# A change to a kernel

A Trainium2 kernel in Tile. Each change is traced through the code before it is run; then its result is given, and at the end why.

## The inputs

From the reference program:

~~~python
D_MODEL = 2048
BATCH = 1
SEQ = 256
DEPTH = 2
CHUNK = 64
N_META = 16
DN_ALPHA = (2 * DEPTH) ** 0.25
DN_BETA = (8 * DEPTH) ** -0.25
LN_EPS = 1e-5
RMS_EPS = 1e-6
S5_WIDTH = D_MODEL // 2
S5_GROUP = 16
S5_GROUPS = S5_WIDTH // S5_GROUP
S5_STATE = 64
MLA_HEADS = D_MODEL // 256
MLA_NOPE = 128
MLA_ROPE = 64
MLA_V = 128
MLA_Q_RANK = D_MODEL // 4
MLA_KV_RANK = D_MODEL // 8
ROPE_BASE = 10000.0
Q_BLOCK = 128
L0_IN = S5_WIDTH + MLA_Q_RANK + MLA_KV_RANK + MLA_ROPE
L0_MIX = S5_WIDTH + MLA_HEADS * MLA_V
SSD_INNER = 2 * D_MODEL
SSD_HEAD_DIM = 64
SSD_HEADS = SSD_INNER // SSD_HEAD_DIM
SSD_GROUPS = 8
SSD_HPG = SSD_HEADS // SSD_GROUPS
SSD_STATE = 128
SSD_CONV = 4
SSD_BLOCK = 128
SSD_CONV_DIM = SSD_INNER + 2 * SSD_GROUPS * SSD_STATE
L1_IN = SSD_INNER + SSD_CONV_DIM + SSD_HEADS
FFN_HIDDEN = -(-(8 * D_MODEL) // (3 * 256)) * 256
kernel_name = "hybrid_s5_mla_ssd_deepnorm_encoder"
_first_inputs = setup_inputs
_narrow_inputs = setup_inputs
~~~

The reference program's inputs, by name, type and shape:

~~~text
x: float32 [1, 256, 2048]
meta_tokens: float32 [16, 2048]
l0_w_in: float32 [2048, 1856]
l0_s5_log_dt: float32 [64]
l0_s5_a_re: float32 [64, 64]
l0_s5_a_im: float32 [64, 64]
l0_s5_b_re: float32 [64, 64, 16]
l0_s5_b_im: float32 [64, 64, 16]
l0_s5_c_re: float32 [64, 16, 64]
l0_s5_c_im: float32 [64, 16, 64]
l0_s5_d: float32 [1024]
l0_s5_w_glu: float32 [1024, 1024]
l0_mla_q_norm: float32 [512]
l0_mla_w_uq: float32 [512, 1536]
l0_mla_kv_norm: float32 [256]
l0_mla_w_ukv: float32 [256, 2048]
l0_w_out: float32 [2048, 2048]
l0_ln1_g: float32 [2048]
l0_ln1_b: float32 [2048]
l0_ffn_w_gate: float32 [2048, 5632]
l0_ffn_w_up: float32 [2048, 5632]
l0_ffn_w_down: float32 [5632, 2048]
l0_ln2_g: float32 [2048]
l0_ln2_b: float32 [2048]
l1_w_in: float32 [2048, 10304]
l1_conv_w: float32 [4, 6144]
l1_conv_b: float32 [6144]
l1_dt_bias: float32 [64]
l1_a_log: float32 [64]
l1_d: float32 [64]
l1_norm_g: float32 [4096]
l1_w_out: float32 [4096, 2048]
l1_ln1_g: float32 [2048]
l1_ln1_b: float32 [2048]
l1_ffn_w_gate: float32 [2048, 5632]
l1_ffn_w_up: float32 [2048, 5632]
l1_ffn_w_down: float32 [5632, 2048]
l1_ln2_g: float32 [2048]
l1_ln2_b: float32 [2048]
~~~

## The kernel

This version passes the check below. Parts that the changes do not touch are left out, as marked.

~~~python
import math
import numpy as np
import concourse.bass as bass
import concourse.tile as tile
from concourse import mybir
F32 = mybir.dt.float32
F32R = mybir.dt.float32r
I32 = mybir.dt.int32
AF = mybir.ActivationFunctionType
ALU = mybir.AluOpType
AX = mybir.AxisListType
PSUM = bass.MemoryType.PSUM
DRAM = bass.MemoryType.DRAM
P = 128
N = 272
NM = 16
NS = 256
D = 2048
DT = 16
KC = 8
ALPHA = 4.0 ** 0.25
LN_EPS = 1e-5
RMS_EPS = 1e-6
SCALE = 192.0 ** -0.5
NHT = 44
HH = 22
def seq_rows(ms, ks, first=0):
    s = [(m, k) for k in ks for m in ms[:first]]
    for m in ms[first:]:
        s += [(m, k) for k in ks]
    return s
KS = list(range(8, 16)) + list(range(8))
PRE = (3, 1, 1, 1, 1, 1, 2)
NPRE = sum(PRE)
def seq_pre(ms, ks):
    s, i = [], 0
    for n in PRE:
        s += [(m, k) for k in ks for m in ms[i:i + n]]
        i += n
    return s + seq_rows(ms[i:], ks)
SEQ = {
# ... lines 42 to 68 left out
VEC = {}
# ... lines 70 to 77 left out
NVEC = _c
class Trunk:
    def __init__(self, tc, A, out, dbg=None):
        self.tc, self.nc, self.A, self.out = tc, tc.nc, A, out
        self.dbg = dbg or {}
        self.uid = 0
    def dump(self, key, ap):
        if key in self.dbg:
            self.nc.sync.dma_start(self.dbg[key], ap)
    def weights(self, name):
        nc, src = self.nc, self.A["w_" + name]
        cache = {}
        def get(i):
            c = i // KC
            if c not in cache:
                cache.clear()
                st = self.wst.tile([P, KC * P], F32, tag="st", name=f"st_{name}_{c}")
# ... lines 95 to 98 left out
                hi = self.whl.tile([P, KC * P], F32R, tag="hi", name=f"hi_{name}_{c}")
                lo = self.whl.tile([P, KC * P], F32R, tag="lo", name=f"lo_{name}_{c}")
# ... lines 101 to 109 left out
    def linear(self, name, rhs, evac, n, pre=None, wide=False):
        nc = self.nc
        seq = SEQ[name]
        before = set(list(dict.fromkeys(m for m, _ in seq))[:NPRE]) if pre else set()
# ... lines 114 to 120 left out
        for i, (m, k) in enumerate(seq):
# ... lines 122 to 127 left out
            if m not in ps:
                ps[m] = self.turn[0].tile([P, 512], F32, tag="mm", name=f"mm_{name}_{m}")
# ... lines 130 to 140 left out
            if wide and nn == NS:
                nc.tensor.matmul(ps[m].rearrange("p (a b) -> p a b", a=2), lhsT=wh, rhs=x2, start=st, stop=False)
                nc.tensor.matmul(o, lhsT=wl, rhs=xh, start=False, stop=left[m] == 0)
            else:
                nc.tensor.matmul(o, lhsT=wh, rhs=xh, start=st, stop=False)
                nc.tensor.matmul(o, lhsT=wh, rhs=xl, start=False, stop=False)
                nc.tensor.matmul(o, lhsT=wl, rhs=xh, start=False, stop=left[m] == 0)
            if left[m] == 0:
                t = ps.pop(m)
# ... lines 150 to 152 left out
                if m not in before:
                    evac(m, o)
                    continue
                done.append((m, o))
                if len(done) < groups[0]:
                    continue
# ... lines 159 to 168 left out
    def merged(self, t, p, q):
        if q is None:
            return p
        self.nc.scalar.copy(t, q)
        self.nc.vector.tensor_tensor(t, t, p, op=ALU.add)
        return t
    def split(self, hi, lo, src):
        self.nc.scalar.copy(hi, src)
        self.nc.vector.tensor_tensor(lo, src, hi, op=ALU.subtract)
    @staticmethod
    def tok(n):
        return (68, 4) if n == N else (128, 2)
    def colsum(self, o, terms, ones, n):
        nc = self.nc
        tn, nt = self.tok(n)
        for i in range(nt):
            for j, t in enumerate(terms):
                last = nc.tensor.matmul(o[:, i:i + 1], lhsT=t[:, tn * i:tn * i + tn], rhs=ones[:, 0:1],
                                        start=j == 0, stop=j == len(terms) - 1)
        return last
    def spread(self, pool, ps, r, n):
        nc = self.nc
        tn, nt = self.tok(n)
        d = pool.tile([P, N], F32, tag="diag", bufs=1, name="diag")[:tn, :n]
        nc.vector.tensor_tensor(d.rearrange("p (a b) -> p a b", b=tn),
                                self.ident[:tn, :tn].unsqueeze(1).to_broadcast([tn, nt, tn]),
                                r.unsqueeze(2).to_broadcast([tn, nt, tn]), op=ALU.mult)
        o = ps.tile([P, 512], F32, tag="s", name="spread")[:, :n]
        nc.tensor.matmul(o, lhsT=self.ones[:tn, :], rhs=d, start=True, stop=True)
        return o
    def rsqrt(self, pool, v, n, act, e=None):
        nc = self.nc
        tn, nt = self.tok(n)
        r = pool.tile([P, 4], F32, tag="rs_r", bufs=2, name="rs_r")[:tn, :nt]
        t = pool.tile([P, 4], F32, tag="rs_t", bufs=2, name="rs_t")[:tn, :nt]
# ... lines 204 to 209 left out
        for _ in range(3 if e is not None else 0):
# ... lines 211 to 214 left out
        for _ in range(0 if e is not None else 1 if act else 3):
# ... lines 216 to 219 left out
    def rms(self, pool, ps, sq, w, n, e=None):
        nc = self.nc
        tn, nt = self.tok(n)
        c = ps.tile([P, 512], F32, tag="s", name="rms_c")[:tn, :nt]
        self.colsum(c, sq, self.ones, n)
        v = pool.tile([P, 4], F32, tag="rs_v", bufs=2, name="rs_v")[:tn, :nt]
        nc.vector.tensor_scalar(v, c, 1.0 / w, RMS_EPS, op0=ALU.mult, op1=ALU.add)
        return self.spread(pool, ps, self.rsqrt(pool, v, n, False, e), n)
    def vec(self, name, i):
        o, w = VEC[name]
        return self.vecs[:, o + i:o + i + 1]
    def ln_begin(self, pool, ps, xs, g=None, b=None, hx=None, late=0, tag=None):
        n = xs[0].shape[-1]
        if hx is not None:
            for j, v in ((N, g), (N + 1, b)):
                v = self.vecs[:, VEC[v][0]:VEC[v][0] + DT]
                self.split(hx[:, :, 0, j], hx[:, :, 1, j], v)
        return dict(pool=pool, ps=ps, xs=xs, n=n, g=g, b=b, hx=hx, late=late, tag=tag)
    def ln_pre(self, st, i):
        nc, x, g = self.nc, st["xs"][i], self.vec(st["g"], i)
        hi, lo = (st["hx"][:, i, c, N - st["n"]:N] for c in range(2))
        nc.scalar.activation(hi, x, AF.Identity, scale=g)
        nc.vector.scalar_tensor_tensor(lo, x, g, hi, op0=ALU.mult, op1=ALU.subtract)
    def ln_fix(self, st, t, p):
        nc, n = self.nc, st["n"]
        w = p.shape[-1] - 2
        c = self.res.tile([P, 2], F32, tag="ln_wc", bufs=4, name="ln_wc")
        nc.scalar.copy(c, p[:, w:w + 2])
        nc.vector.tensor_tensor(t[:, :w], p[:, :w], st["r"][:, n - w:n], op=ALU.mult)
        nc.vector.scalar_tensor_tensor(t[:, :w], st["nm"][:, n - w:n], c[:, 0:1], t[:, :w], op0=ALU.mult, op1=ALU.add)
        nc.scalar.activation(t[:, :w], t[:, :w], AF.Identity, bias=c[:, 1:2])
        return t[:, :w]
# ... lines 252 to 274 left out
    def ln_sums(self, st, i, x):
        nc, pool, n, xs = self.nc, st["pool"], st["n"], st["xs"]
        if i == 0:
            kp = st["ps"].tile([P, 512], F32, tag="s", name="ln_kp")[:, :n]
            nc.tensor.matmul(kp, lhsT=self.ones_first, rhs=x, start=True, stop=True)
            for key in ("k", "s1", "s2"):
                tag, bufs = st["tag"] or ("ln_" + key, 1)
                st[key] = pool.tile([P, N], F32, tag=tag, bufs=bufs, name="ln_" + key)[:, :n]
            if st["hx"] is None:
                st["m3"] = st["ps"].tile([P, 512], F32, tag="s", name="lo_m3")[0:3, :NS]
            nc.scalar.copy(st["k"], kp)
            nc.vector.tensor_tensor(x, x, st["k"], op=ALU.subtract)
            nc.scalar.activation(st["s2"], x, AF.Square)
            return
        q = pool.tile([P, N], F32, tag="ln_q", bufs=3, name="ln_q")[:, :n]
# ... lines 290 to 293 left out
        if i < DT - 2 or st["hx"] is not None:
            (nc.vector if i % 2 else nc.gpsimd).tensor_tensor(st["s1"], xs[0] if i == 1 else st["s1"], x, op=ALU.add)
            nc.gpsimd.tensor_tensor(st["s2"], st["s2"], q, op=ALU.add)
        tn, nt = self.tok(n)
        if st["hx"] is not None:
            if i == DT - 1:
                st["c"] = st["ps"].tile([P, 512], F32, tag="s", name="ln_c")[:tn, :16]
                st["mb"] = st["ps"].tile([P, 512], F32, tag="s", name="ln_mb")[:, :n]
                self.colsum(st["c"][:, 0:nt], [st["s1"]], self.ones_model, n)
                self.colsum(st["c"][:, 8:8 + nt], [st["s2"]], self.ones_model, n)
                nc.tensor.matmul(st["mb"], lhsT=self.ones_model, rhs=st["s1"], start=True, stop=True)
            return
        if i < DT - 2:
# ... lines 307 to 309 left out
        if i == DT - 2:
            st["c"] = st["ps"].tile([P, 512], F32, tag="s", name="ln_c")
        last = i == DT - 1
        o = 16 if last else 0
        c1, c2 = st["c"][:tn, o:o + nt], st["c"][:tn, o + 8:o + 8 + nt]
        a, b = ([x], [q]) if last else ([st["s1"], x], [st["s2"], q])
        self.colsum(c1, a, self.ones_model, n)
        self.colsum(c2, b, self.ones_model, n)
        for j, t in enumerate(a):
            nc.tensor.matmul(st["m3"], lhsT=self.ones_model[:, 0:3], rhs=t, start=not last and j == 0, stop=last)
        if last:
            st["b1"], st["b2"] = c1, c2
        else:
            st["a"] = pool.tile([P, 16], F32, name="ln_a")[:tn]
            nc.scalar.copy(st["a"][:, 0:nt], c1)
            nc.scalar.copy(st["a"][:, 8:8 + nt], c2)
            nc.scalar.activation(pool.tile([P, 1], F32, name="ln_pre"), st["a"][:, 8:9], AF.Sqrt)
    def ln_end(self, st):
        nc, pool, n = self.nc, st["pool"], st["n"]
        tn, nt = self.tok(n)
        sq = pool.tile([P, 4], F32, tag="rs_s", name="ln_sq")[:tn, :nt]
        v = pool.tile([P, 4], F32, tag="rs_v", bufs=2, name="ln_v")[:tn, :nt]
        if st["hx"] is None:
            mu = pool.tile([P, 4], F32, tag="rs_m", name="ln_mu")[:tn, :nt]
            nc.vector.tensor_tensor(mu, st["b1"], st["a"][:, 0:nt], op=ALU.add)
            nc.vector.tensor_tensor(sq, mu, mu, op=ALU.mult)
            nc.vector.tensor_tensor(sq, st["a"][:, 8:8 + nt], sq, op=ALU.subtract)
            nc.vector.scalar_tensor_tensor(v, st["b2"], LN_EPS, sq, op0=ALU.add, op1=ALU.add)
            st["r"] = self.rsqrt(pool, v, n, True)
            return
        nc.scalar.activation(sq, st["c"][:, 0:nt], AF.Square)
        nc.vector.scalar_tensor_tensor(v, st["c"][:, 8:8 + nt], LN_EPS, sq, op0=ALU.add, op1=ALU.subtract)
        r = self.rsqrt(pool, v, n, False)
        rb = self.spread(pool, st["ps"], r, n)
        st["r"] = self.res.tile([P, N], F32, tag="ln_r", name="ln_r")[:, :n]
        st["nm"] = self.res.tile([P, N], F32, tag="ln_nm", name="ln_nm")[:, :n]
        nc.scalar.copy(st["r"], rb)
        nc.vector.scalar_tensor_tensor(st["nm"], st["mb"], -1.0, st["r"], op0=ALU.mult, op1=ALU.mult)
    def ln_apply(self, st, i):
        nc, n, x = self.nc, st["n"], st["xs"][i]
        nc.vector.tensor_tensor(x, x, st["r"], op=ALU.mult)
        nc.vector.tensor_tensor(x, x, st["nm"], op=ALU.add)
        nc.scalar.activation(x, x, AF.Identity, bias=self.vec(st["b"], i), scale=self.vec(st["g"], i))
    def out_begin(self, pool):
        nc = self.nc
        b = pool.tile([P, D], F32, name="lo_b")
        nc.sync.dma_start(b, self.A["ln_last"][1].partition_broadcast(P))
        sel = pool.tile([3, 4], F32, name="lo_sel")
        for j, c in ((0, 1), (2, 2)):
            nc.vector.tensor_scalar(sel[:, j:j + 1], self.ident[0:3, c:c + 1], -1.0 if c == 1 else 1.0, None,
                                    op0=ALU.mult)
            nc.vector.tensor_scalar(sel[:, j + 1:j + 2], self.ident[0:3, c:c + 1], 2.0 if c == 1 else -2.0,
                                    -1.0 if c == 1 else 1.0, op0=ALU.mult, op1=ALU.add)
        g3 = pool.tile([3, D], F32R, name="lo_g")
        for q in range(4):
            f = slice(512 * q, 512 * q + 512)
            w = pool.tile([3, 512], F32, tag="lo_w", bufs=1, name="lo_w")
            wh = pool.tile([3, 512], F32R, tag="lo_wh", bufs=1, name="lo_wh")
            nc.sync.dma_start(w, self.A["ln_last"][0, f].partition_broadcast(3))
            self.parts(g3[:, f], w, wh, sel[:, 2:4])
        return dict(b=b, sel=sel, g=g3, tp=[])
    def parts(self, o, w, wh, sel):
        self.nc.scalar.activation(wh, w, AF.Identity, scale=sel[:, 1:2])
        self.nc.vector.scalar_tensor_tensor(o, w, sel[:, 0:1], wh, op0=ALU.mult, op1=ALU.add)
    def out_scale(self, st, i):
        x, e = st["xs"][i], st["ends"]
        if i == DT - 1:
            e["last"] = st["pool"].tile([P, NS], F32, name="lo_x")
            self.nc.scalar.activation(e["last"], x, AF.Identity, scale=self.vec(st["g"], i))
            return
        self.nc.scalar.activation(x, x, AF.Identity, scale=self.vec(st["g"], i))
    def out_tp(self, st, i, late=False):
        nc, e = self.nc, st["ends"]
        for j in range(8):
            q, h = j // 2, j % 2
            if j == len(e["tp"]):
                if 4 * q + 1 > i or (j > 1 and not late) or (j > 4 and i < DT - 1) or (j > 5 and i < DT):
                    return
                if 1 < j < 6:
                    tp = self.turn[0].tile([P, 512], F32, tag="mm", name="ln_tp")
                    self.turn = self.turn[1:] + self.turn[:1]
                else:
                    tp = st["ps"].tile([P, 512], F32, tag="s", name="ln_tp")
                e["tp"].append([tp, 0])
            t = e["tp"][j]
            while t[1] < 4 and 4 * q + t[1] <= i:
                k = 4 * q + t[1]
                x = e["last"] if k == DT - 1 else st["xs"][k]
                nc.tensor.matmul(t[0][:, 128 * t[1]:128 * t[1] + 128], lhsT=x[:, 128 * h:128 * h + 128],
                                 rhs=self.ident, is_transpose=True, start=t[1] == 0, stop=False)
                t[1] += 1
    def ln_out(self, st):
        nc, pool, e = self.nc, st["pool"], st["ends"]
        mu = pool.tile([3, NS], F32R, name="lo_mu")
        muh = pool.tile([3, NS], F32R, name="lo_muh")
        self.parts(mu, st["m3"], muh, e["sel"][:, 0:2])
        for j in range(8):
            q, h = j // 2, j % 2
# ... lines 408 to 410 left out
            tp = e["tp"][j][0]
            nc.tensor.matmul(tp, lhsT=mu[:, 128 * h:128 * h + 128], rhs=e["g"][:, f], start=False, stop=True)
            o = pool.tile([P, 512], F32, tag="ln_o", bufs=8, name="ln_o")
            r = st["r"][:, h:h + 1]
# ... lines 415 to 417 left out
            else:
                nc.vector.scalar_tensor_tensor(o, tp, r, e["b"][:, f], op0=ALU.mult, op1=ALU.add)
            nc.sync.dma_start(self.out[128 * h:128 * h + 128, f], o)
    def ln_split(self, st):
        for i in KS:
            self.split(st["hx"][:, i, 0, N - st["n"]:N], st["hx"][:, i, 1, N - st["n"]:N], st["xs"][i])
    def run(self):
        tc, nc, A = self.tc, self.nc, self.A
        with tc.tile_pool(name="const", bufs=1) as cp, \
                tc.tile_pool(name="res", bufs=1) as res, \
                tc.tile_pool(name="wst", bufs=4) as self.wst, \
                tc.tile_pool(name="whl", bufs=3) as self.whl, \
                tc.tile_pool(name="mm", bufs=3, space=PSUM) as self.mm, \
                tc.tile_pool(name="scr", bufs=1, space=DRAM) as self.scr:
            self.res = res
            self.vecs = cp.tile([P, NVEC], F32, name="vecs")
            self.ident = cp.tile([P, P], F32, name="ident")
            self.ones_model = cp.tile([P, P], F32, name="ones_model")
            nc.gpsimd.memset(self.ones_model, 1.0 / D)
            self.ones_first = cp.tile([P, P], F32, name="ones_first")
            nc.gpsimd.memset(self.ones_first, 1.0 / P)
            self.ones = cp.tile([P, P], F32, name="ones")
            nc.gpsimd.memset(self.ones, 1.0)
            self.halfpi = cp.tile([P, 1], F32, name="halfpi")
# ... lines 442 to 446 left out
    def operand(self, name):
        return self.res.tile([P, DT, 2, N + 2], F32R, tag="hx", name=name)
    def ffn(self, x, st, layer, n, g, b):
# ... lines 450 to 452 left out
        with tc.tile_pool(name=f"ffn{layer}", bufs=1) as pool, \
                tc.tile_pool(name=f"ffnmx{layer}", bufs=1, space=PSUM) as mx, \
                tc.tile_pool(name=f"ffnps{layer}", bufs=4, space=PSUM) as ps:
# ... lines 456 to 459 left out
            def rhs(k, m, e=0):
                return hx[:, k, :, o:N + e]
            def fix():
                return pool.tile([P, N], F32, tag="fix", bufs=4, name="fix")
            for half in range(2):
                ax = pool.tile([P, HH, 2, n], F32R, tag="ax", name=f"ax{layer}{half}")
                hold = {}
                def evac(m, p, q=None):
                    s = pool.tile([P, n], F32, tag="silu", bufs=5, name="silu")
                    if m < NHT:
                        hold[m] = s
                        behind[0] = nc.scalar.activation(s, self.merged(s, p, q), AF.Silu).ins
                        return
                    j = m - NHT
                    p = self.merged(s, p, q)
                    s = hold.pop(j)
                    behind[1] = nc.vector.tensor_tensor(s, s, p, op=ALU.mult).ins
                    self.split(ax[:, j - half * HH, 0, :], ax[:, j - half * HH, 1, :], s)
                pre = (st, fix) if half == 0 else None
                self.linear(("gu_a", "gu_b")[half] + str(layer), rhs, evac, n, pre, True)
# ... lines 480 to 489 left out
                def rhs_d(k, m):
                    return ax[:, k - half * HH, :, :]
                def evac_d(m, p, q=None):
                    if half == 0:
                        nc.vector.scalar_tensor_tensor(xs[m], xs[m], ALPHA, p, op0=ALU.mult, op1=ALU.add)
                        if q is not None:
                            nc.vector.tensor_tensor(xs[m], xs[m], q, op=ALU.add)
                    else:
                        self.ln_add(st2, m, p, q)
# ... lines 499 to 503 left out
    def layer0_mixer(self, hx):
        tc, nc, A = self.tc, self.nc, self.A
        with tc.tile_pool(name="l0", bufs=1) as pool, \
                tc.tile_pool(name="l0pa", bufs=3, space=PSUM) as pa, \
                tc.tile_pool(name="l0ps", bufs=2, space=PSUM) as ps:
            self.turn = (self.mm,)
            s5_pool = tc.tile_pool(name="s5", bufs=1)
            s5 = s5_pool.__enter__()
            def work(name):
                return pool.tile([P, N], F32, tag="w", bufs=10, name=name)
            loaded = {}
            def rhs(k, m):
                c = k // 2
                if c not in loaded:
                    if c % 4 == 0:
                        loaded["t"] = pool.tile([P, 8, N], F32, tag=f"t{c // 4 + 1}", name="xin")
                    t = loaded[c] = loaded["t"][:, 2 * (c % 4):2 * (c % 4) + 2, :]
                    for j in range(0, 2, 2 if c else 1):
                        e, f = slice(j, 2 if c else j + 1), slice(2 * c + j, 2 * c + 2 if c else j + 1)
                        (nc.sync if c else nc.scalar).dma_start(t[:, e], A["xT"][:, f, :])
                        self.split(hx[:, f, 0, :N], hx[:, f, 1, :N], t[:, e])
                return hx[:, k, :, :N]
            cos = pool.tile([P, N], F32, name="cos")
            sin = pool.tile([P, N], F32, name="sin")
            perm = pool.tile([P, P], F32, name="perm")
            ql = pool.tile([P, 4, N], F32, tag="qr", name="ql")
            kvl = pool.tile([P, 2, N], F32, name="kvl")
            kr = pool.tile([P, N], F32, name="kr")
            u = pool.tile([P, 8, N], F32, name="u")
            sq = {}
            def rope(dst, src):
                xs = work("rope_x")
                nc.scalar.copy(xs, src)
                sw = pa.tile([P, 512], F32, tag="s", name="rope_sw")[:, :N]
                nc.tensor.matmul(sw, lhsT=perm, rhs=xs, start=True, stop=True)
                t = work("rope_t")
                nc.vector.tensor_tensor(t, sw, sin, op=ALU.mult)
                nc.vector.tensor_tensor(xs, xs, cos, op=ALU.mult)
                nc.vector.tensor_tensor(dst, xs, t, op=ALU.add)
            def rms(lat, nt, g, hi, lo):
                tot = work("sq")
                nc.scalar.activation(tot, lat[:, 0, :], AF.Square)
                for i in range(1, nt):
                    q = work("sq")
                    nc.scalar.activation(q, lat[:, i, :], AF.Square)
                    nc.vector.tensor_tensor(tot, tot, q, op=ALU.add)
                r = self.rms(pool, pa, [tot], nt * P, N)
                for i in range(nt):
                    nc.vector.scalar_tensor_tensor(lat[:, i, :], lat[:, i, :], self.vec(g, i), r,
                                                   op0=ALU.mult, op1=ALU.mult)
                    self.split(hi[:, i, :], lo[:, i, :], lat[:, i, :])
            qn = pool.tile([P, 2, 4, N], F32R, tag="t2", name="qn")
            kn = pool.tile([P, 2, 2, N], F32R, name="kn")
            def evac_a(m, p):
                if m < 12:
                    nc.scalar.copy(ql[:, m - 8, :], p)
                    if m == 11:
                        rms(ql, 4, "qg", qn[:, 0], qn[:, 1])
                elif m < 14:
                    nc.scalar.copy(kvl[:, m - 12, :], p)
                    if m == 13:
                        rms(kvl, 2, "kvg", kn[:, 0], kn[:, 1])
                else:
                    rope(kr, p)
            S = S5(self, s5, ps, u)
            def evac_u(m, p):
                nc.scalar.copy(u[:, m, :], p)
                S.run(m)
            def evac_0(m, p):
                if m < 8:
                    nc.scalar.copy(u[:, m, :], p)
                else:
                    evac_a(m, p)
            self.linear("in0b", rhs, evac_0, N)
            S.load()
            for t, a in ((self.ident, "ident"), (self.vecs, "vecs"), (cos, "cos"), (sin, "sin"), (perm, "perm")):
                nc.sync.dma_start(t, A[a])
            S.setup()
            self.linear("in0a", rhs, evac_0, N)
            qk = self.res.tile([P, DT, N], F32, tag="x", name="qk")
            qr = pool.tile([P, 4, N], F32, tag="qr", name="qrope")
            def evac_q(m, p):
                if m < 8:
                    nc.scalar.copy(qk[:, m, :], p)
                else:
                    rope(qr[:, m - 8, :], p)
            self.linear("uq", lambda k, m: qn[:, :, k, :], evac_q, N)
            def evac_k(m, p):
                nc.scalar.copy(qk[:, 8 + m, :], p)
            S.run(0)
            self.linear("ukv", lambda k, m: kn[:, :, k, :], evac_k, N)
            v = pool.tile([P, 3, 1024], F32, tag="t1", name="v")
            wv = []
            for k in range(2):
                w = self.wst.tile([P, KC * P], F32, tag="st", name=f"wv{k}")
                nc.sync.dma_start(w[:, :1024], A["w_v"][k])
                wv.append(w)
            for i, (t0, tn) in enumerate(self.KT):
                for c in range(2):
                    vp = self.mm.tile([P, 512], F32, tag="mm", name="vp")
                    for k in range(2):
                        nc.tensor.matmul(vp[:tn, :], lhsT=kvl[:, k, t0:t0 + tn],
                                         rhs=wv[k][:, 512 * c:512 * c + 512], start=k == 0, stop=k == 1)
                    nc.scalar.copy(v[:tn, i, 512 * c:512 * c + 512], vp[:tn, :])
            self.dump("qk", qk)
            self.dump("qr", qr)
            self.dump("kr", kr)
            self.dump("v", v)
            S.run(1)
            probs = self.scores(pool, work, pa, 0, qk, qr, kr)
            for h in range(8):
                nxt = self.scores(pool, work, pa, h + 1, qk, qr, kr) if h < 7 else None
                last = self.values(work, pa, h, probs, v, qk[:, h, :])
                probs = nxt
                if h < 6:
                    self.linear(f"in0_{h + 2}", rhs, evac_u, N)
            s5_pool.__exit__(None, None, None)
            mx = self.operand("mix")
            for h in range(8):
                self.split(mx[:, 8 + h, 0, :N], mx[:, 8 + h, 1, :N], qk[:, h, :])
            x = self.res.tile([P, DT, N], F32, tag="x", name="x0")
            for c in range(4):
                nc.sync.dma_start(x[:, 4 * c:4 * c + 4, :], A["xT"][:, 4 * c:4 * c + 4, :])
            def mix(k, m):
                return mx[:, k, :, :N]
            def evac_b(m, p):
                nc.vector.scalar_tensor_tensor(x[:, m, :], x[:, m, :], ALPHA, p, op0=ALU.mult, op1=ALU.add)
            self.linear("out0b", mix, evac_b, N)
            gh = pool.tile([P, 4, 2, N], F32R, tag="t1", name="gh")
            gl = pool.tile([P, 4, 2, N], F32R, tag="t2", name="gl")
            gx = [(gh, gl)[i // 4][:, i % 4] for i in range(8)]
            with tc.issue_after(last.ins):
                for i in range(8):
                    nc.scalar.activation(u[:, i, :], u[:, i, :], AF.Gelu_apprx_tanh)
            for i in range(8):
                self.split(gx[i][:, 0, :], gx[i][:, 1, :], u[:, i, :])
            self.dump("g", u)
            def evac_g(m, p):
                s = work("sg")
                nc.scalar.activation(s, p, AF.Sigmoid)
                nc.vector.tensor_tensor(s, s, u[:, m, :], op=ALU.mult)
                self.split(mx[:, m, 0, :N], mx[:, m, 1, :N], s)
            self.linear("glu", lambda k, m: gx[k], evac_g, N)
            ln_pool = tc.tile_pool(name="l0ln", bufs=1)
            st = self.ln_begin(ln_pool.__enter__(), ps, [x[:, i, :] for i in range(DT)],
                               "ln00g", "ln00b", mx, 8)
            def evac_o(m, p):
                self.ln_add(st, m, p)
            self.linear("out0a", mix, evac_o, N)
            self.ln_end(st)
            ln_pool.__exit__(None, None, None)
        return x, st
    QT = ((0, 80, 80), (80, 128, 208), (208, 64, 272))
    KT = ((0, 80), (80, 128), (208, 64))
    def scores(self, pool, work, ps, h, qk, qr, kr):
        nc = self.nc
        ba = ps.tile([P, 512], F32, tag="s", name="sc_a")
        bb = ps.tile([P, 512], F32, tag="s", name="sc_b")
        where = (ba[:, 0:80], ba[:, 80:288], bb[:, 0:272])
        hp = 64 * (h % 2)
        probs = []
        for i, (q0, nq, nk) in enumerate(self.QT):
            s = where[i][:nq, :]
            nc.tensor.matmul(s, lhsT=qk[:, h, q0:q0 + nq], rhs=qk[:, 8 + h, :nk], start=True, stop=False)
            nc.tensor.matmul(s, lhsT=qr[hp:hp + 64, h // 2, q0:q0 + nq], rhs=kr[hp:hp + 64, :nk],
                             start=False, stop=True)
        for i, (q0, nq, nk) in enumerate(self.QT):
            s = where[i][:nq, :]
            if i == 0:
                nc.vector.memset(s[0:16, 16:80], -1e30)
            if i == 1:
                nc.vector.memset(s[0:64, 144:208], -1e30)
            m = pool.tile([P, 1], F32, tag=f"mx{i}", bufs=2, name="mx")[:nq, :]
            z = pool.tile([P, 1], F32, tag=f"sm{i}", bufs=2, name="sm")[:nq, :]
            p = work("prob")[:nq, :nk]
            nc.vector.tensor_reduce(m, s, axis=AX.X, op=ALU.max)
            nc.vector.tensor_scalar(m, m, -SCALE, None, op0=ALU.mult)
            nc.scalar.activation(p, s, AF.Exp, bias=m, scale=SCALE, accum_out=z)
            nc.vector.reciprocal(z, z)
            nc.vector.tensor_scalar(p, p, z, None, op0=ALU.mult)
            probs.append(p)
        return probs
    def values(self, work, ps, h, probs, v, out):
        nc = self.nc
        ta = ps.tile([P, 512], F32, tag="s", name="pt_a")
        ot = self.mm.tile([P, 512], F32, tag="mm", name="att_o")
        o = ot[:, :N]
        dst = (ta[:, 0:272], ta[:, 272:464], ot[:, 288:352])
        for i, (q0, nq, nk) in enumerate(self.QT):
            for j, (k0, kn) in enumerate(self.KT):
                if k0 < nk:
                    nc.tensor.transpose(dst[j][:kn, q0 - k0:q0 - k0 + nq], probs[i][:, k0:k0 + kn],
                                        self.ident[:nq, :nq])
        pts = []
        for j, (k0, kn) in enumerate(self.KT):
            t = work("pt")[:kn, :N - k0]
            nc.scalar.copy(t, dst[j][:kn, :])
            pts.append(t)
        for j, (k0, kn) in enumerate(self.KT):
            nc.tensor.matmul(o[:, k0:N], lhsT=v[:kn, j, 128 * h:128 * h + 128], rhs=pts[j],
                             start=j == 0, stop=j == 2)
        return nc.scalar.copy(out, o)
    def layer1_mixer(self, x, st0):
        tc, nc, A = self.tc, self.nc, self.A
        with tc.tile_pool(name="l1", bufs=1) as pool, \
                tc.tile_pool(name="l1mx", bufs=1, space=PSUM) as mx, \
                tc.tile_pool(name="l1ps", bufs=4, space=PSUM) as ps:
            self.turn = (self.mm, self.mm, mx, self.mm)
            mask = pool.tile([P, 416], F32, name="ssd_mask")
            nc.scalar.dma_start(mask, A["ssd_mask"])
            bt = pool.tile([P, 8, N], F32, name="bt")
            ct = pool.tile([P, 8, NS], F32, name="ct")
            cst = pool.tile([P, 3, 64], F32, name="cst")
            dtt = pool.tile([P, 3, 64], F32, name="dtt")
            csd = self.scr.tile([64, N], F32, name="cs_dram")
            ST = ((0, 128), (128, 128), (256, 16))
            hx = st0["hx"]
            def rhs(k, m, e=0):
                o = N - ncols(m)
                return hx[:, k, :, o:N + e]
            def ncols(m):
                return NS if m < 32 else 260 if 72 <= m < 80 else N
            def conv(m, p, dst, n):
                t = pool.tile([P, N], F32, tag="conv", bufs=3, name="conv")[:, :n]
                i = m - 32
                wo, bo = VEC["cw"][0] + 4 * i, VEC["cb"][0] + i
                w = [self.vecs[:, wo + c:wo + c + 1] for c in range(4)]
                nc.scalar.activation(t, p, AF.Identity, bias=self.vecs[:, bo:bo + 1], scale=w[3])
                for c in (1, 2, 3):
                    nc.vector.scalar_tensor_tensor(t[:, c:], p[:, :n - c], w[3 - c], t[:, c:],
                                                   op0=ALU.mult, op1=ALU.add)
                nd = dst.shape[-1]
                nc.scalar.activation(dst, t[:, n - nd:], AF.Silu)
            def evac_h(m, p):
                if m < 72:
                    conv(m, p, bt[:, m - 64, :], N)
                elif m < 80:
                    conv(m, p, ct[:, m - 72, :], 260)
                else:
                    self.steps(pool, ps, p, cst, dtt, csd, ST)
            def fix():
                return pool.tile([P, N], F32, tag="xs", bufs=8, name="fix")
# ... lines 746 to 752 left out
            def proj(g):
                def evac(m, p, q=None):
                    if m < 32:
                        z = pool.tile([P, NS], F32, tag="z", bufs=8, name="z")
                        nc.scalar.activation(z, self.merged(z, p, q), AF.Silu)
                        z_t[m] = z
                    else:
                        xs = pool.tile([P, N], F32, tag="xs", bufs=8, name="xs")
                        conv(m, p, xs, N)
                        xs_t[m - 32] = xs
                self.linear(f"in1_{g}", rhs, evac, ncols, wide=True)
            def wout(name, ks, first, final):
                def evac(m, p):
                    if first:
                        nc.vector.scalar_tensor_tensor(xl[m], xl[m], ALPHA, p, op0=ALU.mult, op1=ALU.add)
                    elif final:
                        self.ln_add(st, m, p)
                    else:
                        nc.vector.tensor_tensor(xl[m], xl[m], p, op=ALU.add)
                def yr(k, m):
                    return ys[k // 4][:, k % 4]
                self.linear(name, yr, evac, NS)
# ... lines 775 to 791 left out
    def steps(self, pool, ps, p, cst, dtt, csd, ST):
        nc = self.nc
        def tl(tag):
            return pool.tile([P, N], F32, tag="xs", bufs=8, name=tag)
# ... lines 796 to 807 left out
        dt = e
        nc.vector.scalar_tensor_tensor(dt, x, 0.0, y, op0=ALU.max, op1=ALU.add)
        a = pool.tile([P, 1], F32, name="dt_a")
        nc.scalar.activation(a, self.vec("alog", 0), AF.Exp)
# ... lines 812 to 815 left out
        nc.vector.tensor_tensor_scan(cs, one, x, 0.0, ALU.mult, ALU.add)
        nc.sync.dma_start(csd, cs[0:64, :])
        for src, dst in ((cs, cst), (dt, dtt)):
            t = ps.tile([P, 512], F32, tag="s", name="dt_t")
            for i, (s0, sn) in enumerate(ST):
                nc.tensor.transpose(t[:sn, 64 * i:64 * i + 64], src[0:64, s0:s0 + sn], self.ident[0:64, 0:64])
            nc.scalar.copy(dst[:, 0:2, :], t[:, 0:128])
            nc.scalar.copy(dst[0:16, 2, :], t[0:16, 128:192])
    def ssd(self, pool, ps, g, bt, ct, cst, dtt, csd, mask, xs_t, z_t, ST):
        nc = self.nc
        LT = ((0, 0, 256), (256, 112, 144), (400, 240, 16))
        csb = pool.tile([P, 8, NS], F32, tag="csb", name="csb")
        nc.sync.dma_start(csb, csd[8 * g:8 * g + 8, NM:N].partition_broadcast(P))
        cp = ps.tile([P, 512], F32, tag="s", name="cb_p")
        for i, (s0, sn) in enumerate(ST):
            c, l0, ln = LT[i]
            nc.tensor.matmul(cp[:sn, c:c + ln], lhsT=bt[:, g, s0:s0 + sn], rhs=ct[:, g, l0:l0 + ln],
                             start=True, stop=True)
        cb = pool.tile([P, 416], F32, tag="cb", name="cb")
        nc.vector.tensor_tensor(cb[:, 0:400], cp[:, 0:400], mask[:, 0:400], op=ALU.mult)
        nc.vector.tensor_tensor(cb[0:16, 400:416], cp[0:16, 400:416], mask[0:16, 400:416], op=ALU.mult)
        de = pool.tile([P, 8, 416], F32, tag="de", name="de")
        for r in range(8):
            h = 8 * g + r
            for i, (s0, sn) in enumerate(ST):
                c, l0, ln = LT[i]
                nc.vector.tensor_scalar(de[:sn, r, c:c + ln], csb[:sn, r, l0:l0 + ln], cst[:sn, i, h:h + 1], 0.0,
                                        op0=ALU.subtract, op1=ALU.min)
        for half in range(2):
            rs = slice(4 * half, 4 * half + 4)
# ... lines 846 to 851 left out
        xd = pool.tile([P, 3, 512], F32, tag="xd", name="xd")
        for i, (s0, sn) in enumerate(ST):
            t = ps.tile([P, 512], F32, tag="s", name="xs_p")
            for j in range(4):
                nc.tensor.transpose(t[:sn, 128 * j:128 * j + 128], xs_t[4 * g + j][:, s0:s0 + sn], self.ident)
            nc.vector.tensor_tensor(xd[:sn, i, :].rearrange("p (h d) -> p h d", d=64),
                                    t[:sn, :].rearrange("p (h d) -> p h d", d=64),
                                    dtt[:sn, i, 8 * g:8 * g + 8].unsqueeze(2).to_broadcast([sn, 8, 64]), op=ALU.mult)
        yf, tot = [], None
        for j in range(4):
            yp = ps.tile([P, 512], F32, tag="s", name="y_p")
            for i, (s0, sn) in enumerate(ST):
                c, l0, ln = LT[i]
                for e in range(2):
                    nc.tensor.matmul(yp[64 * e:64 * e + 64, l0:l0 + ln],
                                     lhsT=xd[:sn, i, 128 * j + 64 * e:128 * j + 64 * e + 64],
                                     rhs=de[:sn, 2 * j + e, c:c + ln], start=i == 0, stop=i == 2)
            y = pool.tile([P, NS], F32, tag="y", bufs=2, name="y")
# ... lines 870 to 874 left out
            if j:
                q = pool.tile([P, N], F32, tag="ln_q", bufs=3, name="yq")[:, :NS]
                nc.scalar.activation(q, y, AF.Square)
                nc.vector.tensor_tensor(tot, tot, q, op=ALU.add)
            else:
                tot = pool.tile([P, NS], F32, tag="yt", bufs=2, name="yt")
                nc.scalar.activation(tot, y, AF.Square)
            yf.append(y)
        return yf, tot
    def ssd_norm(self, pool, ps, g, f, ys):
        nc = self.nc
        yf, tot = f
        yx = ys[g] = pool.tile([P, 4, 2, NS], F32R, tag="yx", bufs=4, name="yx")
        r = self.rms(pool, ps, [tot], 512, NS, nc.gpsimd)
        for j in range(4):
            nc.vector.scalar_tensor_tensor(yf[j], yf[j], self.vec("ssd_g", 4 * g + j), r, op0=ALU.mult, op1=ALU.mult)
            self.split(yx[:, j, 0, :], yx[:, j, 1, :], yf[j])
class S5:
    def __init__(self, T, pool, ps, u):
        self.T, self.pool, self.ps, self.u = T, pool, ps, u
        self.nc = T.nc
    def t(self, name, shape, dt=F32, bufs=None, tag=None):
        return self.pool.tile([P] + shape, dt, name=name, tag=tag or name, bufs=bufs)
# ... lines 898 to 930 left out
    def zsqr(self, o, a):
        v = self.nc.vector
        t = self.t("zs", [64], tag="cm2", bufs=1).rearrange("p (r a) -> p r a", r=2)
        v.tensor_tensor(t, a, a, op=ALU.mult)
        v.scalar_tensor_tensor(o[:, 1], a[:, 0], 2.0, a[:, 1], op0=ALU.mult, op1=ALU.mult)
        v.tensor_tensor(o[:, 0], t[:, 0], t[:, 1], op=ALU.subtract)
    def expm1(self, x, name):
# ... lines 938 to 941 left out
        v.tensor_scalar(ok, x, -87.0, None, op0=ALU.is_ge)
        v.tensor_scalar(xc, x, -87.0, 88.0, op0=ALU.max, op1=ALU.min)
        v.tensor_scalar(k, xc, 1.4426950408889634, 12582912.0, op0=ALU.mult, op1=ALU.add)
        v.tensor_scalar(k, k, -12582912.0, None, op0=ALU.add)
# ... lines 946 to 957 left out
    def load(self):
        self.prm = self.t("prm", [3, 32], tag="ro0")
        self.nc.sync.dma_start(self.prm, self.T.A["s5p"])
    def setup(self):
        nc, T = self.nc, self.T
# ... lines 963 to 965 left out
        dt, _ = self.expm1(ldt, "dt")
# ... lines 967 to 976 left out
        v.scalar_tensor_tensor(r, k, -3.0199159819e-7, r, op0=ALU.mult, op1=ALU.add)
        v.tensor_scalar(r, r, -3.1415925, 3.1415925, op0=ALU.max, op1=ALU.min)
        z1 = self.t("z1", [2, 32])
        cs, sn = z1[:, 0], z1[:, 1]
# ... lines 981 to 1026 left out
        for j in range(1, 7):
            self.zsqr(wz[:, :, j], wz[:, :, j - 1])
        for (tz, lo, n) in ((ez, 0, 8), (gz, 3, 9)):
            nc.gpsimd.memset(tz[:, 0, :, 0], 1.0)
            nc.gpsimd.memset(tz[:, 1, :, 0], 0.0)
            w, j = 1, lo
            while w < n:
                m = min(w, n - w)
                self.zmul(tz[:, :, :, w:w + m], tz[:, :, :, 0:m], wz[:, :, j], [32, m])
                w, j = 2 * w, j + 1
# ... lines 1037 to 1039 left out
        with self.T.tc.issue_after(behind):
            nc.gpsimd.memset(gb, 0.0)
            for b in range(2):
# ... lines 1043 to 1045 left out
                for z in (ca, kb, m4):
                    nc.gpsimd.memset(z, 0.0)
                self.zb.append((gb, ca, kb, m4))
        self.ready = {}
        self.prep(0)
    def prep(self, q):
        nc, T = self.nc, self.T
        g = nc.gpsimd
        gb, ca, _, _ = self.zb[q % 2]
        s = slice(4 * q, 4 * q + 4)
        bc = self.t("bc", [4, 4, 16], bufs=1)
        nc.sync.dma_start(bc, T.A["s5bc"][:, s])
        cr, ci, nci = self.t("cr", [4, 16]), self.t("ci", [4, 16]), self.t("nci", [4, 16])
        fr = self.fr[:, s].unsqueeze(2).to_broadcast([P, 4, 16])
        fi = self.fi[:, s].unsqueeze(2).to_broadcast([P, 4, 16])
        self.cmul(g, cr, ci, bc[:, :, 2, :], bc[:, :, 3, :], fr, fi, [4, 16])
        nc.scalar.mul(nci, ci, -1.0)
        for (o, n, k0, xr, xi, sign) in ((gb, 4, 1, bc[:, :, 0, :], bc[:, :, 1, :], 1), (ca, 5, 0, cr, ci, -1)):
            ar = self.pr[:, s, k0:k0 + n].unsqueeze(3).to_broadcast([P, 4, n, 16])
            ai = self.pi[:, s, k0:k0 + n].unsqueeze(3).to_broadcast([P, 4, n, 16])
            xn = (nci if sign < 0 else xi).unsqueeze(2).to_broadcast([P, 4, n, 16])
            xr = xr.unsqueeze(2).to_broadcast([P, 4, n, 16])
# ... lines 1068 to 1076 left out
            for h in range(2):
                hs = slice(64 * h, 64 * h + 64)
                nc.scalar.copy(o[hs, 0, :, :, h, :], t1[hs])
                nc.scalar.copy(o[hs, 1, :, :, h, :], t3[hs])
    def prep_pe(self, q):
        nc, T = self.nc, self.T
# ... lines 1083 to 1086 left out
        for ri in range(2):
            tp = self.ps.tile([P, 512], F32, tag="s", name="gt_p")
            for t in range(4):
                nc.tensor.transpose(tp[:, 128 * t:128 * t + 128],
                                    gb[:, ri, t].rearrange("p a b c -> p (a b c)"), T.ident)
            nc.scalar.copy(gt[:, ri].rearrange("p a b -> p (a b)"), tp)
        kp = self.ps.tile([P, 512], F32, tag="s", name="kb_p")[:, :128]
        for t in range(4):
            for ri in range(2):
                nc.tensor.matmul(kp[32 * t:32 * t + 32, :], lhsT=gb[:, ri, t, 3].rearrange("p a b -> p (a b)"),
                                 rhs=ca[:, ri, t, 1:5].rearrange("p a b c -> p (a b c)"),
                                 start=ri == 0, stop=ri == 1)
        for t in range(4):
            b = slice(32 * t, 32 * t + 32)
            nc.scalar.copy(kb[b, :, b], kp[b, :].rearrange("p (a b) -> p a b", b=32))
        ec, es = self.t("ec", [4, 72], bufs=1), self.t("es", [4, 72], bufs=1)
        sh = [P, 4, 9, 8]
# ... lines 1104 to 1111 left out
    def run(self, q):
# ... lines 1113 to 1119 left out
        ud = T.scr.tile([4, 32, N], F32, name=f"u_dram{q}")
        nc.sync.dma_start(ud.rearrange("t r n -> (t r) n"), u[:, q, :])
        u2 = self.t("u2", [4, N], bufs=1)
        for k in range(4):
            nc.sync.dma_start(u2[32 * k:32 * k + 32, :, 0:N - k], ud[:, :, k:N].rearrange("t r n -> r t n"))
        w = []
        for ri in range(2):
            wp = self.ps.tile([P, 512], F32, tag="s", name="w_p")[:, :272].rearrange("p (a b) -> p a b", b=68)
            for t in range(4):
                nc.tensor.matmul(wp[:, t, :], lhsT=gt[:, ri, t, :],
                                 rhs=u2[:, t, :].rearrange("p (c k) -> p c k", k=4)[:, :, 0],
                                 start=True, stop=True)
            w.append(wp)
        c, s = ec[:, :, 0:68], es[:, :, 0:68]
        a1, a2, b1, b2 = (self.t(f"ro{i}", [4, 68]) for i in range(4))
# ... lines 1135 to 1141 left out
        def fl(t):
            return t.rearrange("p a b -> p (a b)")
# ... lines 1144 to 1152 left out
        yp = self.ps.tile([P, 512], F32, tag="s", name="s5y_p")[:, :N]
        yv = yp.rearrange("p (c k) -> p c k", k=4)
        uv = u[:, q, :].rearrange("p (c k) -> p c k", k=4)
        for d in range(4):
            nc.tensor.matmul(yv[:, :, d:4], lhsT=kb[:, 3 - d, :], rhs=uv[:, :, 0:4 - d], start=d == 0, stop=False)
        for k in range(4):
            for ri in range(2):
                for t in range(4):
                    nc.tensor.matmul(yv[32 * t:32 * t + 32, 1:68, k],
                                     lhsT=ca[:, ri, t, 3 - k].rearrange("p a b -> p (a b)"),
                                     rhs=(sr, si)[ri][:, t, 0:67], start=False, stop=k == 3 and ri == 1)
# ... lines 1164 to 1168 left out
def _tiles(w, seq):
    k, m = w.shape
    t = w.reshape(k // P, P, m // P, P).transpose(0, 2, 1, 3)
    ms = np.array([s[0] for s in seq])
    ks = np.array([s[1] for s in seq])
    t = t[ks, ms].reshape(len(seq) // KC, KC, P, P).transpose(0, 2, 1, 3)
    return np.ascontiguousarray(t).reshape(len(seq) // KC, P, KC * P)
def _cols(v):
    return v.reshape(-1, P).T
def arrays(inputs):
    I = {k: np.asarray(v) for k, v in inputs.items()}
    f32 = np.float32
    A = {}
# ... lines 1182 to 1220 left out
    def st(a):
        return a.reshape((32, 2, 64) + a.shape[2:]).transpose((1, 2, 0) + tuple(range(3, a.ndim + 1))).reshape(
            (P, 32) + a.shape[2:])
# ... lines 1224 to 1244 left out
def kernel(**inputs):
    import concourse.bacc as bacc
    from concourse.bass_utils import run_bass_kernel_spmd
    A = arrays(inputs)
    nc = bacc.Bacc("TRN2", target_bir_lowering=False, num_devices=1)
    feed, aps = {}, {}
    for name, a in A.items():
        feed["in_" + name] = a
        aps[name] = nc.dram_tensor("in_" + name, a.shape, mybir.dt.from_np(a.dtype), kind="ExternalInput").ap()
    out = nc.dram_tensor("out_0", (NS, D), F32, kind="ExternalOutput").ap()
# ... lines 1255 to 1260 left out
~~~

## The check

Each version is built for the chip and then run in the instruction-level simulator with its race detector on. The run must end, and the outputs must be finite and agree with the reference within bounds. A version can fail by a data race, a semaphore race, a deadlock, NaN or inf, wrong values, a read of memory that it has not written, or a refusal by the build. The simulator fills memory that was never written with NaN and refuses most reads of bytes that still belong to an earlier tile. Tile gives a tile its slot at its first write; tiles of one tag take their slots in the order in which the code first writes them, while other ready work may be reordered; a deadlock over slots is found when the kernel is built.

## Change 1, to the kernel above

~~~diff
--- before.py
+++ after.py
@@ -596,14 +596,17 @@
             wv = []
             for k in range(2):
                 w = self.wst.tile([P, KC * P], F32, tag="st", name=f"wv{k}")
-                nc.sync.dma_start(w[:, :1024], A["w_v"][k])
-                wv.append(w)
+                nc.sync.dma_start(w, A["w_v"][k])
+                wv.append([self.whl.tile([P, KC * P], F32R, tag=t, name=f"{t}_wv{k}") for t in ("hi", "lo")])
+                self.split(*wv[-1], w)
             for i, (t0, tn) in enumerate(self.KT):
                 for c in range(2):
                     vp = self.mm.tile([P, 512], F32, tag="mm", name="vp")
-                    for k in range(2):
-                        nc.tensor.matmul(vp[:tn, :], lhsT=kvl[:, k, t0:t0 + tn],
-                                         rhs=wv[k][:, 512 * c:512 * c + 512], start=k == 0, stop=k == 1)
+                    terms = [(a, b, k) for k in range(2) for a, b in ((0, 0), (1, 0), (0, 1))]
+                    for a, b, k in terms:
+                        nc.tensor.matmul(vp[:tn, :], lhsT=kn[:, a, k, t0:t0 + tn],
+                                         rhs=wv[k][b][:, 512 * c:512 * c + 512],
+                                         start=(a, b, k) == terms[0], stop=(a, b, k) == terms[-1])
                     nc.scalar.copy(v[:tn, i, 512 * c:512 * c + 512], vp[:tn, :])
             self.dump("qk", qk)
             self.dump("qr", qr)
@@ -653,13 +656,13 @@
             self.ln_end(st)
             ln_pool.__exit__(None, None, None)
         return x, st
-    QT = ((0, 80, 80), (80, 128, 208), (208, 64, 272))
+    QT = ((0, 16, 80), (16, 128, 144), (144, 128, 272))
     KT = ((0, 80), (80, 128), (208, 64))
     def scores(self, pool, work, ps, h, qk, qr, kr):
         nc = self.nc
         ba = ps.tile([P, 512], F32, tag="s", name="sc_a")
         bb = ps.tile([P, 512], F32, tag="s", name="sc_b")
-        where = (ba[:, 0:80], ba[:, 80:288], bb[:, 0:272])
+        where = (ba[:, 0:80], ba[:, 80:224], bb[:, 0:272])
         hp = 64 * (h % 2)
         probs = []
         for i, (q0, nq, nk) in enumerate(self.QT):
@@ -669,10 +672,7 @@
                              start=False, stop=True)
         for i, (q0, nq, nk) in enumerate(self.QT):
             s = where[i][:nq, :]
-            if i == 0:
-                nc.vector.memset(s[0:16, 16:80], -1e30)
-            if i == 1:
-                nc.vector.memset(s[0:64, 144:208], -1e30)
+            nc.vector.memset(s[0:min(nq, 64), nk - 64:nk], -1e30)
             m = pool.tile([P, 1], F32, tag=f"mx{i}", bufs=2, name="mx")[:nq, :]
             z = pool.tile([P, 1], F32, tag=f"sm{i}", bufs=2, name="sm")[:nq, :]
             p = work("prob")[:nq, :nk]
@@ -692,15 +692,17 @@
         for i, (q0, nq, nk) in enumerate(self.QT):
             for j, (k0, kn) in enumerate(self.KT):
                 if k0 < nk:
-                    nc.tensor.transpose(dst[j][:kn, q0 - k0:q0 - k0 + nq], probs[i][:, k0:k0 + kn],
-                                        self.ident[:nq, :nq])
-        pts = []
-        for j, (k0, kn) in enumerate(self.KT):
-            t = work("pt")[:kn, :N - k0]
-            nc.scalar.copy(t, dst[j][:kn, :])
-            pts.append(t)
-        for j, (k0, kn) in enumerate(self.KT):
-            nc.tensor.matmul(o[:, k0:N], lhsT=v[:kn, j, 128 * h:128 * h + 128], rhs=pts[j],
+                    a, kn = max(k0 - q0, 0), min(kn, nk - k0)
+                    nc.tensor.transpose(dst[j][:kn, q0 + a - k0:q0 + nq - k0], probs[i][a:nq, k0:k0 + kn],
+                                        self.ident[a:nq, a:nq])
+        parts = ((0, 0, 80, 0), (1, 0, 64, 80), (1, 64, 128, 144), (2, 0, 64, 208))
+        pts = [work("pt")[:, :N - k0] for k0, _ in self.KT]
+        for j, a, b, q0 in parts:
+            k0 = self.KT[j][0]
+            nc.scalar.copy(pts[j][a:b, q0 - k0:N - k0], dst[j][a:b, q0 - k0:])
+        for j, b, q0, q1 in ((0, 80, 0, N), (1, 64, 80, 144), (1, 128, 144, N), (2, 64, 208, N)):
+            k0 = self.KT[j][0]
+            nc.tensor.matmul(o[:, q0:q1], lhsT=v[:b, j, 128 * h:128 * h + 128], rhs=pts[j][:b, q0 - k0:q1 - k0],
                              start=j == 0, stop=j == 2)
         return nc.scalar.copy(out, o)
     def layer1_mixer(self, x, st0):
~~~

### Trace

1. The diff, hunk by hunk.
   - V projection: `w` (tag "st", 4 slots) is loaded whole and split into F32R tiles of tags "hi" and "lo" (pool whl, 3 slots each). The matmuls into `vp` (tag "mm") read `kn` and those tiles, six terms in place of two.
   - `QT` becomes (0,16,80), (16,128,144), (144,128,272); `where[1]` becomes `ba[:, 80:224]`.
   - One `memset` line replaces the two conditional ones.
   - `values`: transposes take rows `a:nq` and a clipped `kn`. Four copies fill three `pt` tiles (tag "w", 10 slots), and four matmuls fill `o`.

2. Load of `w`. The old destination was `w[:, :1024]` and the tile is `[P, KC * P]` with KC*P = 8*128 = 1024. Both forms name the same 1024 columns, so the whole tile is written before `split` reads it.

3. Split. `self.split(*wv[-1], w)` binds hi, lo, src. ScalarE copies `w` to hi, then VectorE writes lo = w - hi. All are SBUF tiles with 1024 columns. Each `wv[k]` is the list [hi, lo], so `wv[k][b]` has b=0 for hi and b=1 for lo. The names `hi_wv0`, `lo_wv0` and so on are new and are written here before any matmul.

4. Could the whl slots deadlock? The two wv pairs take two of three slots in code order, after the last `ukv` chunk. The third slot can go to the first chunk of `in0_2`, and its successor needs wv0 back. wv0 is freed by the `vp` matmuls, which need `kn` (earlier), wv0, wv1 and "mm" slots. Those slots are freed by `nc.scalar.copy(v[...], vp[:tn, :])`, and all of this stands before `scores` and `in0_2` in the code. The wv1 split needs only its own load and a slot freed by `ukv` matmuls, which wait on nothing later. No edge points forward. `st` is held for less time than before.

5. Who writes `kn`, and with which layout? The tile is `[P, 2, 2, N]`. `rms(kvl, 2, "kvg", kn[:, 0], kn[:, 1])` ends with `self.split(hi[:, i, :], lo[:, i, :], lat[:, i, :])`, so `kn[:, a, k]` is the hi or lo part of latent tile k, after normalization. Old code read `kvl` after that same in-place normalization, so hi+lo stands for the same value. `kn` has its own tag in the printed lines, and `ukv` already reads it.

6. Terms by hand. The list is (0,0,0), (1,0,0), (0,1,0), (0,0,1), (1,0,1), (0,1,1): hi*hi, lo*hi, hi*lo for each k. `start` is true only on the first and `stop` only on the last. Only lo*lo is dropped, as in the narrow branch of `linear`. Each group owns a fresh `vp` bank.

7. Are the F32R operands legal? K=128 at partition 0, M is 80, 128 or 64, N=512 fp32, which is one 2 KiB bank. Both operands are F32R. New here is M below 128 with F32R. The Trainium skill's PSUM page says float32r matmuls force col_grp to 0xf and that bits follow the written quadrants. Nothing accumulates elsewhere in the bank, and only `vp[:tn, :]` is read. The skill states no rule against such an M. No fault follows from printed facts, though a builder rule unknown here remains a small doubt.

8. Masks. The old code let queries 0-15 see keys 0-15, 16-79 see 0-79, 80-143 see 0-143, 144-207 see 0-207, and 208-271 see all.
   - i=0: `s[0:16, 16:80]` is masked, leaving keys 0-15.
   - i=1: rows 0-63 (queries 16-79) lose keys 80-143; rows 64-127 keep 0-143.
   - i=2: rows 0-63 (queries 144-207) lose keys 208-271; the rest keep all.

   The visibility is identical.

9. Score banks. `ba` holds 80 + 144 = 224 columns and `bb` 272. Group i=0 is finished before the `start` of i=1 clears bits in `ba`; the PSUM page says the clear touches bits, not data. The probability tiles are at most 128 x 272 and fit `[P, N]`.

10. Transposes.
   - i=0, j=0: a=0, `dst[0][:80, 0:16]` from `probs[0][0:16, 0:80]`.
   - i=1, j=0: `dst[0][:80, 16:144]`. j=1: a=64, kn=64, `dst[1][:64, 0:64]` from `probs[1][64:128, 80:144]` with `ident[64:128, 64:128]`.
   - i=2, j=0: `dst[0][:80, 144:272]`. j=1: a=0, kn=128, `dst[1][:128, 64:192]`. j=2: a=64, kn=64, `dst[2][:64, 0:64]` from `probs[2][64:128, 208:272]`.

   Input and identity share start partition 64, one of the legal row positions, and the identity block on the diagonal is itself an identity.

11. Could the row-64 transposes collide with other row tiles in the bank of `ta`? Row tiles run together only where their row groups differ. The order is K=16 at row 0, K=128, K=64 at row 64, K=128, K=128. The row-64 transpose shares rows with the full-height one on either side of it into `ta`, and from the K=16 one at row 0 it differs in row tile size, while the PSUM page names the collision for row tiles of one tiling mode. The two of i=1 become ready on the same `probs[1]`, and the full one is first in code. The last row-64 transpose goes to `ot`, and the first matmul into `o` has to wait for copies of the transposes.

12. Copies: is any byte read unwritten? `pts[0][0:80, 0:272]` reads `dst[0]`, filled by 16+128+128 = 272 columns. `pts[1][0:64, 0:192]` reads columns 0-63 from i=1 and 64-191 from i=2. `pts[1][64:128, 64:192]` reads only i=2's block. `pts[2][0:64, 0:64]` reads `dst[2]`. The corner `dst[1][64:128, 0:64]` is never written and never copied.

13. Matmuls into `o`. The first covers 0:272 with 80 keys and `start`. The second covers 80:144 with `pts[1][:64, 0:64]`; the third 144:272 with `pts[1][:128, 64:192]`; the fourth 208:272 with `pts[2][:64, 0:64]` and `stop`. The third skips the unwritten corner exactly. The later three add onto bits set by the first over all 128 partitions. `v[:b, j]` rows are within the 80, 128 and 64 rows written. Pairs left out, such as queries 16-79 with keys 80-143, have probability zero from step 8.

14. Slots of tag "w". Three probs, three next probs and three `pt` tiles make 9 of 10, the same count as before. The first writes go pts[0], pts[1], pts[2], the order of the list. The ScalarE copies at partition 64 keep partitions aligned on both sides.

15. Weighing. No step found a fault. The riskiest new access is the third matmul's read of `pts[1][:128, 64:192]` beside an unwritten corner; the part `(1, 64, 128, 144)` closes it by writing columns 64 to 191 of rows 64 to 127. The remaining doubt is an unknown builder rule on F32R with M of 80 or 64. The forecast is that this version passes.

Verdict before the run: it passes the check (chance of passing: 88 in 100).

### Result

The version passed the check. It also gave the right result on a Trainium2 chip.

## Why change 1 passed

A near version read memory that it had not written, or went out of bounds:

~~~text
RuntimeError: Attempt to read data for psum tensor pt_a_1890 (id: 64) accessed memory that's potentially conflicting with
  - sc_b_1823 (line 664, 
~~~

From that version to this one:

~~~diff
--- before.py
+++ after.py
@@ -657,5 +657,5 @@
             ln_pool.__exit__(None, None, None)
         return x, st
-    QT = ((0, 16, 16), (16, 128, 144), (144, 128, 272))
+    QT = ((0, 16, 80), (16, 128, 144), (144, 128, 272))
     KT = ((0, 80), (80, 128), (208, 64))
     def scores(self, pool, work, ps, h, qk, qr, kr):
@@ -663,5 +663,5 @@
         ba = ps.tile([P, 512], F32, tag="s", name="sc_a")
         bb = ps.tile([P, 512], F32, tag="s", name="sc_b")
-        where = (ba[:, 0:16], ba[:, 16:160], bb[:, 0:272])
+        where = (ba[:, 0:80], ba[:, 80:224], bb[:, 0:272])
         hp = 64 * (h % 2)
         probs = []
@@ -673,6 +673,5 @@
         for i, (q0, nq, nk) in enumerate(self.QT):
             s = where[i][:nq, :]
-            if i:
-                nc.vector.memset(s[0:64, nk - 64:nk], -1e30)
+            nc.vector.memset(s[0:min(nq, 64), nk - 64:nk], -1e30)
             m = pool.tile([P, 1], F32, tag=f"mx{i}", bufs=2, name="mx")[:nq, :]
             z = pool.tile([P, 1], F32, tag=f"sm{i}", bufs=2, name="sm")[:nq, :]
~~~

The easiest place to break is the copy out of `pt_a`. The part `(0, 0, 80, 0)` copies rows 0 to 79, columns 0 to 271, of `dst[0]`, and the matmul row `(0, 80, 0, N)` reads all 80 rows. Every one of those bytes must come from a transpose.

`QT[0] = (0, 16, 80)` ensures it. With nk = 80 the code gives kn = min(80, 80) = 80, so the first transpose writes `dst[0][:80, 0:16]`. The other two fill columns 16 to 143 and 144 to 271. The `memset` masks keys 16 to 79 for queries 0 to 15, so the extra rows hold probability zero.

The near version had `(0, 16, 16)`. There kn = min(80, 16) = 16: only rows 0 to 15 of columns 0 to 15 were written, while the copy took 80 rows. Rows 16 to 79 of those columns were left from the bank's previous tile. The message names the read tile `pt_a` and the older tile `sc_b`, whose scores cover 128 rows and columns 0 to 271; it does not print the reading instruction, but among the three copies that read `pt_a` only that one takes bytes which no transpose wrote. The deciding rule, that most reads of bytes still belonging to an earlier tile are refused, this copy's among them, comes from the message and the simulator. This version also ran correctly on the chip; no chip run of the near version is shown.

The trace in hindsight. Steps 10 and 12 decided it: `dst[0][:80, 0:16]` is written by the first transpose, and the copy of `dst[0]` over 80 rows and 272 columns finds each byte filled (16 + 128 + 128 = 272). Step 8 adds the zero probabilities that make the extra rows harmless. Step 15 named the unwritten corner of `pts[1]` as the riskiest access; the near run broke instead at rows 16 to 79 of `dst[0]`, which step 12 had covered. The doubt in step 7 about F32R operands with M of 80 or 64 is settled: the build accepted them and the chip gave the right result. Step 4 rested partly on left-out lines of `get` and `linear`.

To carry over. When attention blocks are re-cut and their transposes are clipped to the keys of each block, check for every column range that the rows written by the transposes cover the rows taken by the copy out of PSUM, the smallest block first.
